# A change to a kernel

A Trainium2 kernel in raw Bass. Each change is traced through the code before it is run; then its result is given, and at the end why.

## The inputs

From the reference program:

~~~python
D_MODEL = 2048
BATCH = 1
SEQ = 256
DEPTH = 2
PLE_DIM = 256
D_A = D_MODEL // 2
A_GROUPS = 8
CONV_A_WIDTH = 31
D_B = D_MODEL // 2
RG_HEADS = 8
RG_HEAD_DIM = D_B // RG_HEADS
CONV_B_WIDTH = 4
RG_C = 8.0
SB_HEADS = 16
SB_HEAD_DIM = D_MODEL // SB_HEADS
BLOCK_Q = 128
D_FF = 4 * D_MODEL
N_EVEN = (DEPTH + 1) // 2
N_ODD = DEPTH // 2
EPS = 1e-6
D_IN_REC = 2 * D_A + 2 * D_B
kernel_name = "hybrid_conformer_rglru_stickbreaking_trunk"
_drawn_inputs = setup_inputs
def setup_inputs(seed: int = 0) -> dict:
    key = jax.random.key(seed)
    ks = jax.random.split(key, 32)
    f32 = jnp.float32
    nrm = lambda k, shape, fan_in: jax.random.normal(k, shape, f32) * (fan_in ** -0.5)
    gain = lambda k, shape: 1.0 + 0.05 * jax.random.normal(k, shape, f32)
    small = lambda k, shape: 0.02 * jax.random.normal(k, shape, f32)
    a_c = jax.random.uniform(ks[16], (N_EVEN, D_B), f32, 0.9, 0.999)
    a0 = a_c ** (1.0 / RG_C)
    rg_lambda = jnp.log(a0) - jnp.log1p(-a0)
    return {
        "x": jax.random.normal(ks[0], (BATCH, SEQ, D_MODEL), f32),
        "p": jax.random.normal(ks[1], (DEPTH, BATCH, SEQ, PLE_DIM), f32),
        "norm_mix_g": gain(ks[2], (DEPTH, D_MODEL)),
        "norm_mlp_g": gain(ks[3], (DEPTH, D_MODEL)),
        "norm_ple_g": gain(ks[4], (DEPTH, D_MODEL)),
        "norm_f_g": gain(ks[5], (D_MODEL,)),
        "w_in_rec": nrm(ks[6], (N_EVEN, D_MODEL, D_IN_REC), D_MODEL),
        "conv_a_w": nrm(ks[7], (N_EVEN, CONV_A_WIDTH, D_A), CONV_A_WIDTH),
        "conv_a_b": small(ks[8], (N_EVEN, D_A)),
        "ln_a_g": gain(ks[9], (N_EVEN, D_A)),
        "ln_a_b": small(ks[10], (N_EVEN, D_A)),
        "conv_b_w": nrm(ks[11], (N_EVEN, CONV_B_WIDTH, D_B), CONV_B_WIDTH),
        "conv_b_b": small(ks[12], (N_EVEN, D_B)),
        "w_rg_a": nrm(ks[13], (N_EVEN, RG_HEADS, RG_HEAD_DIM, RG_HEAD_DIM), RG_HEAD_DIM),
        "b_rg_a": small(ks[14], (N_EVEN, D_B)),
        "w_rg_x": nrm(ks[15], (N_EVEN, RG_HEADS, RG_HEAD_DIM, RG_HEAD_DIM), RG_HEAD_DIM),
        "b_rg_x": small(ks[17], (N_EVEN, D_B)),
        "rg_lambda": rg_lambda,
        "w_out_rec": nrm(ks[18], (N_EVEN, D_A + D_B, D_MODEL), D_A + D_B),
        "w_qkv": nrm(ks[19], (N_ODD, D_MODEL, 3 * D_MODEL), D_MODEL),
        "w_o_attn": nrm(ks[20], (N_ODD, D_MODEL, D_MODEL), D_MODEL),
        "w_mlp_up": nrm(ks[21], (DEPTH, D_MODEL, D_FF), D_MODEL),
        "w_mlp_down": nrm(ks[22], (DEPTH, D_FF, D_MODEL), D_FF),
        "w_ple_proj": nrm(ks[23], (DEPTH, PLE_DIM, D_MODEL), PLE_DIM),
        "w_ple_gate": nrm(ks[24], (DEPTH, D_MODEL, D_MODEL), D_MODEL),
    }
def setup_inputs(seed=0):
    import zlib
    import numpy as np
    out = dict(_drawn_inputs(seed))
    spreads = {}
    factors = {'norm_ple_g': 7.326, 'conv_a_b': 3.157, 'ln_a_b': 6.832, 'b_rg_a': 52.824, 'b_rg_x': 29.04}
    for name, (base, spread) in spreads.items():
        noise = np.random.default_rng([zlib.crc32(name.encode()), seed]).standard_normal(out[name].shape)
        drawn = base * np.exp(spread * noise) if base else spread * noise
        out[name] = __import__('jax').numpy.asarray(drawn.astype(out[name].dtype))
    for name, factor in factors.items():
        out[name] = (out[name] * factor).astype(out[name].dtype)
    return out
~~~

## The kernel

This version passes the check below. Parts that the changes do not touch are left out, as marked.

~~~python
from contextlib import ExitStack
import concourse.bass as bass
from concourse import mybir
P = 128
D = 2048
T = 256
FF = 4 * D
PLE = 256
DA = D // 2
DB = D // 2
CA = 31
CB = 4
DH = 128
NT = D // P
NG = D // T
CHUNK = 1024
NRAW = 4
NSPL = 8
EPS = 1e-6
PAD_A = CA - 1
PAD_B = CB - 1
XRP = PAD_B + T + 1
ALU = mybir.AluOpType
ACT = mybir.ActivationFunctionType
# ... lines 25 to 32 stand in the diff
G_OUTA, C_OUTA = 32, 87
G_MLP0, C_MLP0 = 40, 103
G_GATE0, C_GATE0 = 104, 359
G_QKV, C_QKV = 112, 391
G_PLE1, C_PLE1 = 136, 487
G_OUT1, C_OUT1 = 144, 492
G_MLP1, C_MLP1 = 152, 524
G_GATE1, C_GATE1 = 216, 780
# ... lines 41 to 48 stand in the diff
CONV_A_B = CONV_A_W + 8 * CA
LN_G = CONV_A_B + 8
LN_B = LN_G + 8
CONV_B_W = LN_B + 8
CONV_B_B = CONV_B_W + 8 * CB
RG_BA = CONV_B_B + 8
RG_BX = RG_BA + 8
LAMBDA = RG_BX + 8
NPAR = LAMBDA + 8
def trunk(nc, xT, pT, par, w_in, w_rg_a, w_rg_x, w_out, w_qkv, w_o, w_up, w_down, w_proj, w_gate, outT):
    with ExitStack() as ctx:
        def sb(name, shape, dt=F32):
            return ctx.enter_context(nc.sbuf_tensor(name, shape, dt))
        def sem(name):
            return ctx.enter_context(nc.semaphore(name))
        raw = sb("raw", [P, NRAW, 4, 256])
        spl = sb("spl", [P, NSPL, 4, 2, 256], F32R)
        h = sb("h", [P, NT, T])
        cross = sb("cross", [P, 2, T])
        tv = sb("tv", [P, 2, T])
        nacc = sb("nacc", [P, T])
# ... lines 70 to 76 left out
        onesA = sb("onesA", [P, P])
        epsb = sb("epsb", [P, 1])
# ... lines 79 to 81 left out
        XA = sb("XA", [P, NT, 2, T], F32R)
        with nc.sbuf_tensor("glu", [P, 8, PAD_A + T], F32) as glu, \
                nc.sbuf_tensor("xrp", [P, 2, XRP], F32) as xrp, \
                nc.sbuf_tensor("rest", [P, 8 * 2 * T - 8 * (PAD_A + T) - 2 * XRP], F32), \
                nc.sbuf_tensor("rg", [P, 8, 2, T], F32) as rg:
            pass
        XB = sb("XB", [P, NT, 2, T], F32R)
        with nc.sbuf_tensor("qk0", [P, 2, 2, 2, T], F32R) as qk0, nc.sbuf_tensor("v0", [P, 2, 2, T], F32R) as v0, \
# ... lines 90 to 95 stand in the diff
                nc.sbuf_tensor("dg", [P, NDG, P], F32) as dg, nc.sbuf_tensor("ident", [P, P], F32) as ident:
            pass
        qk1 = sb("qk1", [P, 2, 2, 2, T], F32R)
# ... lines 99 to 102 left out
        ps = ctx.enter_context(nc.psum_tensor("ps", [P, 4, 512], F32))
        Z = ctx.enter_context(nc.psum_tensor("Z", [P, 2, 512], F32))
        O = ctx.enter_context(nc.psum_tensor("O", [P, 2, 512], F32))
        raw_landed = [sem(f"raw_landed{i}") for i in range(NRAW)]
        hi_ready = sem("hi_ready")
        lo_ready = sem("lo_ready")
        chunk_used = sem("chunk_used")
# ... lines 110 to 113 left out
        sum_ready = sem("sum_ready")
# ... lines 115 to 120 left out
        stat_ready = sem("stat_ready")
# ... lines 122 to 133 left out
        glu_ready = sem("glu_ready")
        conv_step = sem("conv_step")
        dg_ready = sem("dg_ready")
        dg_used = sem("dg_used")
        conv_taken = sem("conv_taken")
        xr_step = sem("xr_step")
        xr_hi = sem("xr_hi")
        xr_tiles = sem("xr_tiles")
        gr_scaled = sem("gr_scaled")
        gr_ready = sem("gr_ready")
        rg_done = sem("rg_done")
        rg_cross = sem("rg_cross")
        rg_sum = sem("rg_sum")
        rg_act = sem("rg_act")
        rg_vec = sem("rg_vec")
        ln_part = sem("ln_part")
        ln_stat = sem("ln_stat")
        ln_act = sem("ln_act")
        ln_vec = sem("ln_vec")
# ... lines 153 to 176 left out
        yb_tiles = sem("yb_tiles")
        ya_tiles = sem("ya_tiles")
# ... lines 179 to 183 left out
        def bcast(ap, n):
            return ap.unsqueeze(1).broadcast_to([P, n, ap.shape[-1]])
        def par_col(c):
            return params[:, bass.ds(c, 1)]
# ... lines 188 to 191 left out
        def _(sp):
# ... lines 193 to 196 left out
            def load_group(m, it, w, col, row0=0, rows=(0, 4, 8, 12)):
                for j, r in enumerate(rows):
                    src = w[bass.ds(row0 + r * P, 4 * P), bass.ds(col, 256)]
                    load(m + j, it, src.rearrange("(t p) n -> p t n", p=P))
# ... lines 201 to 221 left out
            for k in range(4):
                sp.dma_start(h[:, 4 * k:4 * k + 4, :], xT[4 * k * P:(4 * k + 4) * P, :].rearrange(
                    "(t p) n -> p t n", p=P)).then_inc(x_landed[k], 16)
                if k == 0:
                    sp.dma_start(params[:, :], par).then_inc(par_landed, 16)
# ... lines 227 to 240 stand in the diff
            half_square(C_OUTB, w_out[0], DA)
            load_ple(C_PLE0, 0)
            half_square(C_OUTA, w_out[0], 0)
# ... lines 244 to 259 left out
        def _(pool):
# ... lines 261 to 271 left out
            pool.affine_select(out=ident[:, :], in_=y2[:, 0:P], compare_op=ALU.is_equal, fill=0.0, base=0,
                               pattern=[[-1, P]], channel_multiplier=1)
            pool.affine_select(out=mask[:, :], in_=tl[:, 1, 0:P], compare_op=ALU.is_gt, fill=0.0, base=0,
# ... lines 275 to 281 stand in the diff
                n_ = len(rows)
                for j in range(n_):
                    if mid is not None and j == n_ // 2:
                        mid()
                    if tiles is not None:
                        pe.wait_ge(*tiles[j])
                    pe.wait_ge(lo_ready, it * 8 + (m + j + 1))
                    w = spl[:, (m + j) % NSPL, :, :, :]
                    for q in range(4):
                        kt = rows[j] + q
                        first, last = j == 0 and q == 0, j == n_ - 1 and q == 3
                        for o in range(2):
                            c = slice(o * P, (o + 1) * P)
                            if tokens_out:
                                pe.matmul(ps[:, b + o, :], x[:, kt, 0, c], w[:, q, :, :], start=first, stop=False)
                                mm = pe.matmul(ps[:, b + o, 0:256], x[:, kt, 1, c], w[:, q, 0, :],
                                               start=False, stop=last)
                            else:
# ... lines 300 to 306 stand in the diff
                    pe.wait_ge(rstd_ready, n)
                mm = pe.matmul(Z[:, 0, 0:256], onesD[:, :], nacc[:, :], start=True, stop=True)
                if columns:
                    for t in range(2):
                        mm = pe.matmul(Z[:, 0, 256 + t:257 + t], nacc[:, t * P:(t + 1) * P], onesD[:, 0:1],
                                       start=False, stop=True, skip_group_check=True)
                mm.then_inc(stat_ready, 1)
            def after_res(f):
                return [(res_tiles, f + 2 * j + 2) for j in range(4)]
# ... lines 316 to 390 left out
            def after_norm(g, m, x, f_in, norm):
                first_pair(g, m, x, f_in, norm)
                with pe.Fori(1, 4) as i:
# ... lines 394 to 452 stand in the diff
                g, m = G_QKV + 3 * s, C_QKV + 12 * s
                gemm(g, i * 6, m, i * 3, XB, after_res(24) if first else None)
                if first:
                    stats(3, columns=True)
                gemm(g + 1, i * 6, m + 4, i * 3, XB, mid=None if first else lambda: suffix_sums(s - 1, i))
                gemm(g + 2, i * 6, m + 8, i * 3, XB, tokens_out=True,
                     mid=None if first else lambda: values(s - 1, i, (s - 1) % 2))
# ... lines 460 to 474 left out
        def _(act):
            def copy(out, in_, scale=1.0):
                return act.activation(out, in_, ACT.Copy, scale=scale)
            def split(m, it=0):
                if m < CHUNKS:
                    act.wait_ge(raw_landed[m % NRAW], it * (16 * 8 // NRAW) + 16 * (m // NRAW + 1))
                    if counts(m - NSPL + 1, it):
                        act.wait_ge(chunk_used, it * 8 + (m - NSPL + 1))
                    copy(spl[:, m % NSPL, :, 0, :], raw[:, m % NRAW, :, :]).then_inc(hi_ready, 1)
# ... lines 484 to 489 stand in the diff
                act.wait_ge(*ready)
                b = 2 * (g % 2)
                copy(cross[:, :, :], ps[:, b:b + 2, 256:512]).then_inc(cross_copied, 1)
            def group_done(m, it):
                return chunk_used, it * 8 + (m + 4)
            def norm(n, columns=False):
                act.wait_ge(stat_ready, n + 1)
                r = act.activation(rB[:, :], Z[:, 0, 0:256], ACT.Sqrt, bias=epsb[:, :])
                if columns:
                    r = act.activation(rC[:, :], Z[:, 0, 256:258], ACT.Sqrt, bias=epsb[:, :])
                r.then_inc(root_ready, 1)
# ... lines 501 to 583 left out
            act.activation(small[:, 1, :], small[:, 0, :], ACT.Exp, scale=-1.0).then_inc(lam_exp, 1)
            for f in range(8):
                if f >= 1:
                    act.wait_ge(sq_folded, 2 * f)
# ... lines 588 to 626 stand in the diff
            def rg_tanh():
                for t in range(8):
                    r = act.activation(mlt[:, t, :], rg[:, t, 0, :], ACT.Tanh, scale=lamc[:, t:t + 1])
                r.then_inc(rg_act, 1)
# ... lines 631 to 638 stand in the diff
            rg_tanh()
            split(C_GLU + NSPL + 2)
            split(C_GLU + NSPL + 3)
            take_cross(G_GLU, 0, group_done(C_GLU, 0))
            act.wait_ge(rg_vec, 3)
            act.activation(mlt[:, :, :], mlt[:, :, :], ACT.Sqrt).then_inc(rg_act, 1)
            period(C_GLU + 4, 0)
            take_cross(G_GLU + 1, 0, group_done(C_GLU + 4, 0))
# ... lines 647 to 698 stand in the diff
                    period(m, i, 2)
                    take_cross(G_OUTA + s, i * 4, (chunk_used, i * 8 + (m + 2)))
                    residual(i * 4 + (H_OUTA + s), i * 8 + 2 * s, 1, XA)
            mlp(G_MLP0, C_MLP0, 0, H_MLP0, 1, XB, 2, XA)
            gates(G_GATE0, C_GATE0, 0, H_GATE0, 2, 3, XB)
            def soft_exp(pr, i):
                act.wait_ge(z_ready, i * 2 + (pr + 1))
                act.activation(te[:, :, :], Z[:, :, 0:384], ACT.Abs).then_inc(z_abs, 1)
                act.wait_ge(z_abs, i * 2 + (pr + 1))
                act.activation(te[:, :, :], te[:, :, :], ACT.Exp, scale=-1.0).then_inc(z_exp, 1)
                act.wait_ge(z_exp, i * 2 + (pr + 1))
                act.activation(te[:, :, :], te[:, :, :], ACT.Ln, bias=1.0).then_inc(z_log, 1)
            def soft_round(pr, i):
                act.wait_ge(soft_ready, i * 2 + (pr + 1))
                copy(ws[:, :, 0, :], tl[:, :, :]).then_inc(soft_hi, 1)
            def weights_exp(pr, i):
                act.wait_ge(logw_cut, i * 2 + (pr + 1))
                act.activation(tl[:, :, :], te[:, :, :], ACT.Exp).then_inc(w_exp, 1)
            def weights_round(pr, i):
                act.wait_ge(w_ready, i * 2 + (pr + 1))
                copy(ws[:, :, 0, :], tl[:, :, :]).then_inc(w_hi, 1)
            def out_round(pr, i):
                act.wait_ge(o_ready, i * 2 + (pr + 1))
# ... lines 722 to 728 stand in the diff
                        steps[q](s - 1, i)
                    split(m + NSPL + q, i * 3)
                take_cross(g, i * 6, group_done(m, i * 3))
# ... lines 732 to 735 left out
                copy(out, tv[:, :, :]).then_inc(qk_hi, 1)
# ... lines 737 to 758 left out
        def _(dve):
            def split(m, it=0):
                if m < CHUNKS:
                    dve.wait_ge(hi_ready, it * 8 + (m + 1))
# ... lines 763 to 768 stand in the diff
            def lo_of(X, t0, n, v):
                return dve.tensor_tensor(X[:, bass.ds(t0, n), 1, :], v, X[:, bass.ds(t0, n), 0, :].bitcast(F32),
                                         ALU.subtract)
            def take_sum(g, gi, out=None):
                b = 2 * (g % 2)
                dve.wait_ge(cross_copied, gi + (g + 1))
                dve.tensor_tensor(tv[:, :, :] if out is None else out, cross[:, :, :], ps[:, b:b + 2, 0:256],
                                  ALU.add).then_inc(sum_ready, 1)
            def scaled(g, gi, out, done):
                dve.wait_ge(sum_ready, gi + (g + 1))
                dve.tensor_tensor(out, tv[:, :, :], bcast(rB[:, :], 2), ALU.mult).then_inc(done, 1)
            def norm(n, columns=False):
                dve.wait_ge(root_ready, n + 1)
                r = dve.reciprocal(rB[:, :], rB[:, :])
                if columns:
                    r = dve.reciprocal(rC[:, :], rC[:, :])
                r.then_inc(rstd_ready, 1)
                dve.wait_ge(rstd_ready, n + 1)
# ... lines 787 to 914 left out
            def short_conv(c):
                for n in range(2 * CB):
# ... lines 917 to 920 left out
                    o = pp[:, bass.ds(t, 1), :]
                    if k == 0:
                        r = dve.tensor_scalar(o, x, w, par_col(t + CONV_B_B), ALU.mult, ALU.add)
# ... lines 924 to 958 stand in the diff
                dve.wait_ge(glu_ready, c + 1)
# ... lines 960 to 978 stand in the diff
            for t in range(8):
                r = dve.tensor_tensor_scan(rg[:, t, 0, :], dec[:, t, :], rg[:, t, 1, :], 0.0, ALU.mult, ALU.add)
            r.then_inc(rg_vec, 1)
            split(C_GLU + 4 + NSPL + 2)
            dve.wait_ge(rg_vec, 5)
# ... lines 984 to 1045 stand in the diff
                    period(C_OUTA + 2 * s, i, 2)
                    take_sum(G_OUTA + s, i * 4)
                    dve.wait_ge(sum_ready, i * 4 + (G_OUTA + s + 1))
# ... lines 1049 to 1053 left out
            def keep_earlier_keys(done):
                d = tl[:, :, :].rearrange("p e (b n) -> p e b n", n=P)[:, :, 0:3:2, :]
                dve.tensor_tensor(d, d, mask[:, :].unsqueeze(1).unsqueeze(1).broadcast_to([P, 2, 2, P]),
                                  ALU.mult).then_inc(done, 1)
            def soft_sum(pr, i):
# ... lines 1059 to 1063 left out
            def soft_rest(pr, i):
# ... lines 1065 to 1067 left out
            def weights_cut(pr, i):
                dve.wait_ge(logw_ready, i * 2 + (pr + 1))
                dve.tensor_scalar(te[:, :, :], z, 0.0, None, ALU.min).then_inc(logw_cut, 1)
            def weights_mask(pr, i):
                dve.wait_ge(w_exp, i * 2 + (pr + 1))
                keep_earlier_keys(w_ready)
            def weights_rest(pr, i):
                dve.wait_ge(w_hi, i * 2 + (pr + 1))
                dve.tensor_tensor(ws[:, :, 1, :], tl[:, :, :], ws[:, :, 0, :].bitcast(F32),
                                  ALU.subtract).then_inc(w_split, 1)
            def out_rest(pr, i):
                dve.wait_ge(o_hi, i * 2 + (pr + 1))
# ... lines 1080 to 1086 stand in the diff
                        steps[q](s - 1, i)
                    split(m + NSPL + q, i * 3)
                take_sum(g, i * 6)
                if first and part == 0:
                    norm(3, columns=True)
                dve.wait_ge(sum_ready, i * 6 + (g + 1))
                if part == 0:
                    dve.scalar_tensor_tensor(out=tv[:, :, :], in0=tv[:, :, :], scalar=float(DH) ** -0.5,
                                             in1=bcast(rB[:, :], 2), op0=ALU.mult, op1=ALU.mult).then_inc(qk_scaled, 1)
                elif part == 1:
                    dve.tensor_tensor(tv[:, :, :], tv[:, :, :], bcast(rB[:, :], 2), ALU.mult).then_inc(qk_scaled, 1)
# ... lines 1098 to 1102 left out
                X = vv[s] if part == 2 else qk[s][:, part, :, :, :]
# ... lines 1104 to 1158 left out
~~~

## The check

Each version is built for the chip and then run in the instruction-level simulator with its race detector on. The run must end, and the outputs must be finite and agree with the reference within bounds. A version can fail by a data race, a semaphore race, a deadlock, NaN or inf, wrong values, a read of memory that it has not written, or a refusal by the build. The simulator fills memory that was never written with NaN and refuses most reads of bytes that still belong to an earlier tile.

## Change 1, to the kernel above

~~~diff
--- before.py
+++ after.py
@@ -25,8 +25,8 @@
 F32 = mybir.dt.float32
 F32R = mybir.dt.float32r
 AX_X = mybir.AxisListType.X
-G_REC, C_REC = 0, 0
-C_RG = 32
+G_REC, C_REC = 0, 2
+C_RG = 8
 G_GLU, C_GLU = 8, 34
 G_OUTB, C_OUTB = 16, 66
 G_PLE0, C_PLE0 = 24, 82
@@ -41,8 +41,8 @@
 CHUNKS = 812
 H_OUTB, H_OUTA, H_MLP0, H_GATE0, H_OUT1, H_MLP1, H_GATE1 = 0, 8, 16, 48, 56, 64, 96
 NDG = 14
-CSTEPS = CA + 1
-PRE, PER_HALF = 3, 14
+CA_PE = 24
+CSTEPS = 39
 LAM_STEPS = 17
 GAIN = 0
 CONV_A_W = GAIN + 7 * NT
@@ -90,6 +90,8 @@
                 nc.sbuf_tensor("te", [P, 2, 384], F32) as te:
             pass
         pp = sb("pp", [P, NT, T])
+        with nc.sbuf_tensor("wrg", [P, 2, 4, 2, 256], F32R) as wrg:
+            pass
         with nc.sbuf_tensor("mlt", [P, 8, T], F32) as mlt, nc.sbuf_tensor("dec", [P, 8, T], F32) as dec:
             pass
         with nc.sbuf_tensor("y", [P, 8, T], F32) as y, nc.sbuf_tensor("y2", [P, T], F32) as y2, \
@@ -227,14 +229,14 @@
                 src = w_in[0, k * 4 * P:(k + 1) * 4 * P, 2 * DA:2 * DA + 256]
                 load(k, 0, src.rearrange("(t p) n -> p t n", p=P))
             load_group(4, 0, w_in[0], 2 * DA + DB)
-            with sp.Fori(1, 4) as i:
-                load_group(C_REC, i, w_in[0], i * 256 + 2 * DA)
-                load_group(C_REC + 4, i, w_in[0], i * 256 + 2 * DA + DB)
             for j, w in enumerate((w_rg_a, w_rg_x)):
                 m = C_RG + j
                 sp.wait_ge(lo_ready, m - NRAW + 1)
                 dst = raw[:, m % NRAW, :, :].rearrange("p a (b n) -> p (a b) n", b=2)
                 sp.dma_start(dst, w[0].rearrange("h i j -> i h j")).then_inc(raw_landed[m % NRAW], 16)
+            with sp.Fori(1, 4) as i:
+                load_group(C_REC, i, w_in[0], i * 256 + 2 * DA)
+                load_group(C_REC + 4, i, w_in[0], i * 256 + 2 * DA + DB)
             with sp.Fori(0, 4) as i:
                 load_group(C_GLU, i, w_in[0], i * 256)
                 load_group(C_GLU + 4, i, w_in[0], i * 256 + DA)
@@ -275,7 +277,7 @@
                                pattern=[[1, P]], channel_multiplier=-1).then_inc(consts_ready, 1)
         @block.tensor
         def _(pe):
-            def gemm(g, gi, m, it, x, tiles=None, rows=(0, 4, 8, 12), tokens_out=False, mid=None):
+            def gemm(g, gi, m, it, x, tiles=None, rows=(0, 4, 8, 12), tokens_out=False, mid=None, releases=1):
                 b = 2 * (g % 2)
                 if counts(g - 1, gi):
                     pe.wait_ge(sum_ready, gi + (g - 1))
@@ -300,7 +302,7 @@
                                 pe.matmul(ps[:, b + o, :], w[:, q, 0, c], x[:, kt, :, :], start=first, stop=False)
                                 mm = pe.matmul(ps[:, b + o, 0:256], w[:, q, 1, c], x[:, kt, 0, :],
                                                start=False, stop=last)
-                    mm.then_inc(chunk_used, 1)
+                    mm.then_inc(chunk_used, releases if j == n_ - 1 else 1)
             def stats(n, columns=False):
                 pe.wait_ge(sq_folded, 16 * (n + 1))
                 if n > 0:
@@ -394,59 +396,57 @@
                     for s in range(2):
                         gemm(g + s, i * 2, m + 4 * s, i, x)
             pe.wait_ge(consts_ready, 1)
-            gemm(G_REC, 0, C_REC, 0, XA, after_res(0))
-            gemm(G_REC + 1, 0, C_REC + 4, 0, XA, mid=lambda: stats(0))
-            with pe.Fori(1, 4) as i:
+            gemm(G_REC, 0, 0, 0, XA, after_res(0))
+            gemm(G_REC + 1, 0, 4, 0, XA, mid=lambda: stats(0), releases=3)
+            def rg_head(pair, j):
+                B = (Z, O)[j]
+                if j == 0:
+                    pe.wait_ge(xr_tiles, pair + 1)
+                if pair > 0:
+                    pe.wait_ge(rg_sum, 2 * pair + j - 1)
+                for a in range(2):
+                    x, w = XB[:, 8 + 2 * pair + j, :, :], wrg[:, a, pair, :, j * P:(j + 1) * P]
+                    pe.matmul(B[:, a, :], w[:, 0, :], x, start=True, stop=False)
+                    mm = pe.matmul(B[:, a, 0:256], w[:, 1, :], x[:, 0, :], start=False, stop=True)
+                mm.then_inc(rg_done, 1)
+            pe.wait_ge(lo_ready, C_RG + 2)
+            for i in range(1, 4):
                 for s in range(2):
-                    gemm(G_REC + s, i * 2, C_REC + 4 * s, i, XA)
-            pe.wait_ge(lo_ready, C_RG + 2)
-            for t in range(8):
-                B = (Z, O)[t % 2]
-                if t % 2 == 0:
-                    pe.wait_ge(xr_tiles, t // 2 + 1)
-                if t >= 2:
-                    pe.wait_ge(rg_sum, t - 1)
-                for a in range(2):
-                    w = spl[:, (C_RG + a) % NSPL, t // 2, :, (t % 2) * P:(t % 2 + 1) * P]
-                    pe.matmul(B[:, a, :], w[:, 0, :], XB[:, 8 + t, :, :], start=True, stop=False)
-                    mm = pe.matmul(B[:, a, 0:256], w[:, 1, :], XB[:, 8 + t, 0, :], start=False, stop=True)
-                if t < 7:
-                    mm.then_inc(rg_done, 1)
-                else:
-                    mm.then_inc(chunk_used, 2)
-            def conv(pair, count, tap, slots, first=False):
-                if first:
+                    gemm(G_REC + 2 * i + s, 0, C_REC + 8 * i + 4 * s, 0, XA)
+                    rg_head(i - 1, s)
+            rg_head(3, 0)
+            rg_head(3, 1)
+            def conv(pair, count, tap, n):
+                if tap == 0:
                     pe.wait_ge(glu_ready, pair + 1)
-                for k, slot in enumerate(slots):
+                for k in range(tap, tap + n):
                     pe.wait_ge(dg_ready, count + (k + 1))
-                    pe.matmul(O[:, 0, 0:256], dg[:, slot, :], glu[:, bass.ds(pair * 2 + 1, 1), bass.ds(tap + k, T)],
-                              start=first and k == 0, stop=False, skip_group_check=True).then_inc(dg_used, 1)
+                    pe.matmul(O[:, 0, 0:256], dg[:, k % NDG, :], glu[:, bass.ds(pair * 2 + 1, 1), k:k + T],
+                              start=(k == 0), stop=(k == CA_PE - 1), skip_group_check=True).then_inc(dg_used, 1)
             gemm(G_GLU, 0, C_GLU, 0, XA)
             pe.wait_ge(rg_sum, 8)
             gemm(G_GLU + 1, 0, C_GLU + 4, 0, XA)
             with pe.Fori(1, 4) as c:
-                def taps(tap, n):
-                    conv(c - 1, c * CA + (tap - CA), tap, [k % NDG for k in range(tap, tap + n)], tap == 0)
-                gemm(G_GLU, c * 2, C_GLU, c, XA, mid=lambda: taps(0, 8))
-                taps(8, 8)
-                gemm(G_GLU + 1, c * 2, C_GLU + 4, c, XA, mid=lambda: taps(16, 8))
-                taps(24, 7)
-            done = 3 * CA
-            def out_half(g, m, rows, tiles, taps=None):
-                with pe.Fori(0, 2) as i:
-                    for s in range(4):
-                        gemm(g + s, i * 4, m + 2 * s, i, XB, tiles, rows)
-                        if taps is not None:
-                            a, b = taps[s], taps[s + 1]
-                            conv(3, i * PER_HALF + (done + PRE + a), i * PER_HALF + (PRE + a),
-                                 [k % 7 for k in range(a, b)])
-            conv(3, done, 0, range(7, 7 + PRE), True)
-            out_half(G_OUTB, C_OUTB, (8, 12), [(yb_tiles, 1)] * 2, (0, 4, 7, 11, 14))
+                for s in range(2):
+                    def taps(tap):
+                        conv(c - 1, c * CA_PE - CA_PE, tap, 6)
+                    gemm(G_GLU + s, c * 2, C_GLU + 4 * s, c, XA, mid=lambda: taps(12 * s))
+                    taps(12 * s + 6)
+            def ln_mean(n):
+                pe.wait_ge(ln_part, n)
+                pe.matmul(Z[:, 0, 0:256], onesA[:, :], nacc[:, :], start=True, stop=True).then_inc(ln_stat, 1)
+            for s in range(NG):
+                gemm(G_OUTB + s, 0, C_OUTB + 2 * s, 0, XB, [(yb_tiles, 1)] * 2, (8, 12))
+                if s < 4:
+                    conv(3, 3 * CA_PE, 6 * s, 6)
+                if s == 4:
+                    ln_mean(1)
+                if s == 6:
+                    ln_mean(2)
             ple(G_PLE0, C_PLE0, 0, range(8))
-            for n in range(2):
-                pe.wait_ge(ln_part, n + 1)
-                pe.matmul(Z[:, 0, 0:256], onesA[:, :], nacc[:, :], start=True, stop=True).then_inc(ln_stat, 1)
-            out_half(G_OUTA, C_OUTA, (0, 4), [(ya_tiles, 1)] * 2)
+            with pe.Fori(0, 2) as i:
+                for s in range(4):
+                    gemm(G_OUTA + s, i * 4, C_OUTA + 2 * s, i, XB, [(ya_tiles, 1), (ya_tiles, 2)], (0, 4))
             mlp(G_MLP0, C_MLP0, XA, XB, 8, 1, 0)
             after_norm(G_GATE0, C_GATE0, XA, 16, 2)
             def pair(s, i, first):
@@ -484,6 +484,10 @@
             def period(m, it, k=4):
                 for q in range(k):
                     split(m + NSPL + q, it)
+            def split_rg(j):
+                m = C_RG + j
+                act.wait_ge(raw_landed[m % NRAW], 16 * (m // NRAW + 1))
+                copy(wrg[:, j, :, 0, :], raw[:, m % NRAW, :, :]).then_inc(hi_ready, 1)
             def take_cross(g, gi, ready):
                 if counts(g, gi):
                     act.wait_ge(sum_ready, gi + g)
@@ -588,39 +592,55 @@
                 squares(2 * f)
                 if f % 2 == 1:
                     split(4 + f // 2)
-            def rec_pair(c, first):
-                period(C_REC, c)
-                take_cross(G_REC, c * 2, group_done(C_REC, c))
-                if first:
-                    norm(0)
+            def round_x(c):
                 act.wait_ge(xr_step, c * 9 + 9)
                 copy(XB[:, bass.ds(c * 2 + 8, 2), 0, :], pp[:, bass.ds(c * 2, 2), :]).then_inc(xr_hi, 1)
-                period(C_REC + 4, c)
-                take_cross(G_REC + 1, c * 2, group_done(C_REC + 4, c))
+            def gelu_gate(c):
                 act.wait_ge(gr_scaled, c + 1)
                 act.activation(pp[:, bass.ds(c * 2 + 8, 2), :], tv[:, :, :], ACT.Gelu_apprx_tanh).then_inc(gr_ready, 1)
-            rec_pair(0, True)
-            with act.Fori(1, 4) as c:
-                rec_pair(c, False)
-            for t in range(8):
-                B = (Z, O)[t % 2]
-                if t < 7:
-                    act.wait_ge(rg_done, t + 1)
-                else:
-                    act.wait_ge(chunk_used, C_RG + 2)
-                if t == 0:
-                    act.wait_ge(sum_ready, G_GLU)
-                else:
-                    act.wait_ge(rg_sum, t)
-                copy(cross[:, :, :], B[:, :, 256:512]).then_inc(rg_cross, 1)
-            period(C_RG, 0, 2)
-            act.wait_ge(rg_sum, 8)
-            def rg_sigmoid(a, bias):
-                for t in range(8):
-                    r = act.activation(rg[:, t, a, :], rg[:, t, a, :], ACT.Sigmoid, bias=par_col(bias + t))
+            def head_cross(pair, j, sums):
+                act.wait_ge(rg_done, pair * 2 + (j + 1))
+                act.wait_ge(*sums)
+                copy(cross[:, :, :], (Z, O)[j][:, :, 256:512]).then_inc(rg_cross, 1)
+            def head_sigmoids(pair):
+                act.wait_ge(rg_sum, pair * 2 + 2)
+                for j in range(2):
+                    for a, bias in enumerate((RG_BA, RG_BX)):
+                        o = rg[:, bass.ds(pair * 2 + j, 1), a, :]
+                        r = act.activation(o, o, ACT.Sigmoid, bias=par_col(pair * 2 + (bias + j)))
                 r.then_inc(rg_act, 1)
+            def rec_pair(c):
+                period(C_REC, c)
+                if not isinstance(c, int):
+                    act.wait_ge(rg_sum, c * 2 - 2)
+                take_cross(G_REC, c * 2, group_done(C_REC, c))
+                round_x(c)
+                head_cross(c - 1, 0, (sum_ready, c * 2 + 1))
+                period(C_REC + 4, c)
+                act.wait_ge(rg_sum, c * 2 - 1)
+                take_cross(G_REC + 1, c * 2, group_done(C_REC + 4, c))
+                gelu_gate(c)
+                head_cross(c - 1, 1, (sum_ready, c * 2 + 2))
+                head_sigmoids(c - 1)
+            for j in range(2):
+                split_rg(j)
+            for m in (10, 11):
+                split(m)
+            take_cross(G_REC, 0, (chunk_used, 4))
+            norm(0)
+            round_x(0)
+            for m in range(12, 18):
+                split(m)
+            take_cross(G_REC + 1, 0, (chunk_used, 8))
+            gelu_gate(0)
+            rec_pair(1)
+            with act.Fori(2, 4) as c:
+                rec_pair(c)
+            head_cross(3, 0, (rg_sum, 6))
+            head_cross(3, 1, (rg_sum, 7))
+            head_sigmoids(3)
             def rg_exp():
-                act.wait_ge(rg_act, 1)
+                act.wait_ge(rg_act, 4)
                 act.wait_ge(lam_chain, LAM_STEPS)
                 for t in range(8):
                     act.activation(dec[:, t, :], rg[:, t, 0, :], ACT.Exp, scale=nlamc[:, t:t + 1])
@@ -631,8 +651,6 @@
             def glu_gate(c):
                 act.wait_ge(glu_scaled, c + 1)
                 act.activation(tv[:, :, :], tv[:, :, :], ACT.Sigmoid).then_inc(glu_sig, 1)
-            rg_sigmoid(0, RG_BA)
-            rg_sigmoid(1, RG_BX)
             split(C_GLU + NSPL)
             rg_exp()
             split(C_GLU + NSPL + 1)
@@ -647,52 +665,50 @@
             glu_gate(0)
             act.wait_ge(rg_vec, 6)
             copy(XB[:, 8:16, 0, :], pp[:, 0:8, :]).then_inc(rg_act, 1)
-            def tap_matrices(pair, count, tap, n, slot):
-                for k in range(n):
-                    if tap + k >= NDG:
+            def tap_matrices(pair, count, tap, n):
+                if tap == 0 and (not isinstance(pair, int) or pair > 0):
+                    act.wait_ge(dg_used, count)
+                for k in range(tap, tap + n):
+                    if k >= NDG:
                         act.wait_ge(dg_used, count + (k + 1 - NDG))
-                    act.activation(dg[:, (slot + k) % NDG, :], ident[:, :], ACT.Copy,
-                                   scale=par_col((pair * 2 + 1) * CA + (tap + CONV_A_W + k))).then_inc(dg_ready, 1)
-            def take_conv(pair):
-                act.wait_ge(dg_used, pair * CA + CA)
-                act.activation(y[:, bass.ds(pair * 2 + 1, 1), :], O[:, 0:1, 0:256], ACT.Identity,
-                               bias=par_col(pair * 2 + (1 + CONV_A_B))).then_inc(conv_taken, 1)
-            with act.Fori(1, 4) as c:
-                for g, m, tap in ((G_GLU, C_GLU, 0), (G_GLU + 1, C_GLU + 4, 16)):
-                    for q in range(4):
-                        a, b = tap + 4 * q, min(tap + 4 * q + 4, CA)
-                        tap_matrices(c - 1, c * CA + (a - CA), a, b - a, a)
-                        split(m + NSPL + q, c)
-                    take_cross(g, c * 2, group_done(m, c))
+                    act.activation(dg[:, k % NDG, :], ident[:, :], ACT.Copy,
+                                   scale=par_col((pair * 2 + 1) * CA + (CONV_A_W + k))).then_inc(dg_ready, 1)
+            def glu_pair(c):
+                for q in range(8):
+                    tap_matrices(c - 1, c * CA_PE - CA_PE, 3 * q, 3)
+                    split(C_GLU + NSPL + q, c)
+                    if q % 4 == 3:
+                        take_cross(G_GLU + q // 4, c * 2, group_done(C_GLU + q - 3, c))
                 glu_gate(c)
-                take_conv(c - 1)
-            done = 3 * CA
-            tap_matrices(3, done, 0, PRE, 7)
-            with act.Fori(0, 2) as i:
-                for s, (a, b) in enumerate(((0, 4), (4, 7), (7, 11), (11, 14))):
-                    for k in range(a, b):
-                        act.wait_ge(dg_used, i * PER_HALF + (done + PRE + k - 6))
-                        act.activation(dg[:, k % 7, :], ident[:, :], ACT.Copy,
-                                       scale=par_col(i * PER_HALF + (7 * CA + CONV_A_W + PRE + k))
-                                       ).then_inc(dg_ready, 1)
-                    period(C_OUTB + 2 * s, i, 2)
-                    take_cross(G_OUTB + s, i * 4, (chunk_used, i * 8 + (C_OUTB + 2 * s + 2)))
-            take_conv(3)
+            glu_pair(1)
+            with act.Fori(2, 4) as c:
+                glu_pair(c)
             def ple_cross(g, m, layer, units):
                 for u in units:
                     take_cross(g + u, 0, (ple_done, 7 * layer + u + 1) if u < 7 else (chunk_used, m + 5))
-            ple_cross(G_PLE0, C_PLE0, 0, range(8))
+            for s in range(NG):
+                if s < 4:
+                    tap_matrices(3, 3 * CA_PE, 6 * s, 6)
+                period(C_OUTB + 2 * s, 0, 2)
+                take_cross(G_OUTB + s, 0, (chunk_used, C_OUTB + 2 * s + 2))
+                if s == 5:
+                    act.wait_ge(ln_vec, 1)
+                    act.activation(dec[:, :, :], y[:, :, :], ACT.Square).then_inc(ln_act, 1)
+            act.wait_ge(ln_stat, 2)
+            act.activation(nacc[:, :], Z[:, 0, 0:256], ACT.Sqrt, bias=epsb[:, :]).then_inc(ln_act, 1)
+            ple_cross(G_PLE0, C_PLE0, 0, range(3))
+            for k in range(2):
+                act.wait_ge(ln_vec, 3 + k)
+                for t in range(4 * k, 4 * k + 4):
+                    r = act.activation(y[:, t, :], y[:, t, :], ACT.Silu, scale=par_col(LN_G + t), bias=par_col(LN_B + t))
+                    if t == 4 * k + 1:
+                        ple_cross(G_PLE0, C_PLE0, 0, (3 + 2 * k,))
+                r.then_inc(ln_act, 1)
+                act.wait_ge(ln_act, 3 + 2 * k)
+                copy(XB[:, 4 * k:4 * k + 4, 0, :], y[:, 4 * k:4 * k + 4, :]).then_inc(ln_act, 1)
+                ple_cross(G_PLE0, C_PLE0, 0, (4 + 2 * k,))
+            ple_cross(G_PLE0, C_PLE0, 0, (7,))
             period(C_PLE0, 0, 5)
-            act.wait_ge(ln_vec, 1)
-            act.activation(dec[:, :, :], y[:, :, :], ACT.Square).then_inc(ln_act, 1)
-            act.wait_ge(ln_stat, 2)
-            act.activation(tv[:, 0, :], Z[:, 0, 0:256], ACT.Sqrt, bias=epsb[:, :]).then_inc(ln_act, 1)
-            act.wait_ge(ln_vec, 3)
-            for t in range(8):
-                r = act.activation(y[:, t, :], y[:, t, :], ACT.Silu, scale=par_col(LN_G + t), bias=par_col(LN_B + t))
-            r.then_inc(ln_act, 1)
-            act.wait_ge(ln_act, 3)
-            copy(XB[:, 0:8, 0, :], y[:, :, :]).then_inc(ln_act, 1)
             with act.Fori(0, 2) as i:
                 for s in range(4):
                     m = C_OUTA + 2 * s
@@ -722,7 +738,7 @@
                 copy(XA[:, bass.ds(i * 4 + 2 * pr, 2), 0, :], O[:, :, 0:256]).then_inc(o_hi, 1)
             def qkv(part, s, i, first=False):
                 g, m = G_QKV + 3 * s + part, C_QKV + 12 * s + 4 * part
-                steps = ((None, soft_exp, soft_round, None), (None, None, weights_exp, weights_round),
+                steps = ((soft_exp, soft_round, None, None), (None, None, weights_exp, weights_round),
                          (None, None, None, out_round))[part]
                 for q in range(4):
                     if steps[q] is not None and not first:
@@ -763,6 +779,12 @@
                     s = spl[:, m % NSPL, :, :, :]
                     dve.tensor_tensor(s[:, :, 1, :], raw[:, m % NRAW, :, :], s[:, :, 0, :].bitcast(F32),
                                       ALU.subtract).then_inc(lo_ready, 1)
+            def split_rg(j):
+                m = C_RG + j
+                dve.wait_ge(hi_ready, m + 1)
+                s = wrg[:, j, :, :, :]
+                dve.tensor_tensor(s[:, :, 1, :], raw[:, m % NRAW, :, :], s[:, :, 0, :].bitcast(F32),
+                                  ALU.subtract).then_inc(lo_ready, 1)
             def period(m, it, k=4):
                 for q in range(k):
                     split(m + NSPL + q, it)
@@ -924,35 +946,50 @@
                     else:
                         r = dve.scalar_tensor_tensor(out=o, in0=x, scalar=w, in1=o, op0=ALU.mult, op1=ALU.add)
                     r.then_inc(xr_step, 1)
-            def rec_pair(c, first):
-                period(C_REC, c)
-                if not first:
-                    dve.wait_ge(gr_ready, c)
+            def x_value(c):
                 take_sum(G_REC, c * 2)
-                if first:
+                if isinstance(c, int) and c == 0:
                     norm(0)
                 scaled(G_REC, c * 2, xrp[:, :, PAD_B:PAD_B + T], xr_step)
                 short_conv(c)
                 dve.wait_ge(xr_hi, c + 1)
                 lo_of(XB, c * 2 + 8, 2, pp[:, bass.ds(c * 2, 2), :]).then_inc(xr_tiles, 1)
-                period(C_REC + 4, c)
+            def gate_value(c):
                 take_sum(G_REC + 1, c * 2)
                 scaled(G_REC + 1, c * 2, tv[:, :, :], gr_scaled)
-            rec_pair(0, True)
+            def head_sum(pair, j):
+                dve.wait_ge(rg_cross, pair * 2 + (j + 1))
+                dve.tensor_tensor(rg[:, bass.ds(pair * 2 + j, 1), :, :], cross[:, :, :].unsqueeze(1),
+                                  (Z, O)[j][:, :, 0:256].unsqueeze(1), ALU.add).then_inc(rg_sum, 1)
+            def rec_pair(c):
+                period(C_REC, c)
+                dve.wait_ge(gr_ready, c)
+                x_value(c)
+                head_sum(c - 1, 0)
+                period(C_REC + 4, c)
+                gate_value(c)
+                head_sum(c - 1, 1)
+            for j in range(2):
+                split_rg(j)
+            for m in (10, 11):
+                split(m)
+            x_value(0)
+            for m in range(12, 18):
+                split(m)
+            gate_value(0)
             with dve.Fori(1, 4) as c:
-                rec_pair(c, False)
-            for t in range(8):
-                B = (Z, O)[t % 2]
-                dve.wait_ge(rg_cross, t + 1)
-                dve.tensor_tensor(rg[:, t, :, :], cross[:, :, :], B[:, :, 0:256], ALU.add).then_inc(rg_sum, 1)
-            period(C_RG, 0, 2)
+                rec_pair(c)
+            head_sum(3, 0)
+            head_sum(3, 1)
             def glu_value(c):
                 take_sum(G_GLU, c * 2)
                 scaled(G_GLU, c * 2, glu[:, bass.ds(c * 2, 2), PAD_A:], glu_val)
                 dve.wait_ge(glu_val, c + 1)
-            def glu_gate(c):
+            def glu_gate(c, meanwhile=None):
                 take_sum(G_GLU + 1, c * 2)
                 scaled(G_GLU + 1, c * 2, tv[:, :, :], glu_scaled)
+                if meanwhile is not None:
+                    meanwhile()
                 dve.wait_ge(glu_sig, c + 1)
                 gl = glu[:, bass.ds(c * 2, 2), PAD_A:]
                 dve.tensor_tensor(gl, gl, tv[:, :, :], ALU.mult).then_inc(glu_ready, 1)
@@ -960,19 +997,19 @@
             r_, i_ = rg[:, :, 0, :], rg[:, :, 1, :]
             dve.wait_ge(gr_ready, 4)
             split(C_GLU + NSPL)
-            dve.wait_ge(rg_act, 2)
+            dve.wait_ge(rg_act, 4)
             dve.tensor_tensor(i_, i_, pp[:, 0:8, :], ALU.mult).then_inc(rg_vec, 1)
             split(C_GLU + NSPL + 1)
             split(C_GLU + NSPL + 2)
-            dve.wait_ge(rg_act, 3)
+            dve.wait_ge(rg_act, 5)
             dve.tensor_tensor(r_, dec[:, :, :], dec[:, :, :], ALU.mult).then_inc(rg_vec, 1)
+            split(C_GLU + NSPL + 3)
             dve.wait_ge(rg_vec, 2)
             dve.scalar_tensor_tensor(out=mlt[:, :, :], in0=r_, scalar=1.0, in1=mlt[:, :, :],
                                      op0=ALU.add, op1=ALU.mult).then_inc(rg_vec, 1)
-            split(C_GLU + NSPL + 3)
             glu_value(0)
             split(C_GLU + 4 + NSPL)
-            dve.wait_ge(rg_act, 4)
+            dve.wait_ge(rg_act, 6)
             dve.tensor_tensor(i_, i_, mlt[:, :, :], ALU.mult).then_inc(rg_vec, 1)
             split(C_GLU + 4 + NSPL + 1)
             dve.wait_ge(rg_vec, 4)
@@ -984,62 +1021,87 @@
             dve.tensor_tensor(pp[:, 0:8, :], r_, pp[:, 8:16, :], ALU.mult).then_inc(rg_vec, 1)
             split(C_GLU + 4 + NSPL + 3)
             glu_gate(0)
-            dve.wait_ge(rg_act, 5)
+            dve.wait_ge(rg_act, 7)
             lo_of(XB, 8, 8, pp[:, 0:8, :]).then_inc(yb_tiles, 1)
-            def conv(pair, base, n0, n1):
-                yt, y2t = y[:, bass.ds(pair * 2, 1), :], y2[:, :].unsqueeze(1)
-                for n in range(n0, n1):
+            def conv(pair, base, q):
+                first, y2t, second = y[:, bass.ds(pair * 2, 1), :], y2[:, :].unsqueeze(1), y[:, bass.ds(pair * 2 + 1, 1), :]
+                def step(n):
+                    return n + n // 4
+                if q == 0:
+                    dve.wait_ge(glu_ready, pair + 1)
+                for n in range(4 * q, 4 * q + 4):
+                    o = (first, y2t)[n % 2]
+                    if n < CA:
+                        x, w = glu[:, bass.ds(pair * 2, 1), n:n + T], par_col(pair * (2 * CA) + (CONV_A_W + n))
+                    if n >= 2:
+                        dve.wait_ge(conv_step, base + step(n - 2 if n < CA else n - 1) + 1)
                     if n == 0:
-                        dve.wait_ge(glu_ready, pair + 1)
-                    if n >= 2:
-                        dve.wait_ge(conv_step, base + (n - 1 if n < CA else n))
-                    if n == CA:
-                        r = dve.tensor_tensor(yt, yt, y2t, ALU.add)
+                        r = dve.tensor_scalar(o, x, w, par_col(pair * 2 + CONV_A_B), ALU.mult, ALU.add)
+                    elif n == 1:
+                        r = dve.tensor_scalar(o, x, w, None, ALU.mult)
+                    elif n < CA:
+                        r = dve.scalar_tensor_tensor(out=o, in0=x, scalar=w, in1=o, op0=ALU.mult, op1=ALU.add)
                     else:
-                        x = glu[:, bass.ds(pair * 2, 1), n:n + T]
-                        w = par_col(pair * (2 * CA) + (CONV_A_W + n))
-                        if n == 0:
-                            r = dve.tensor_scalar(yt, x, w, par_col(pair * 2 + CONV_A_B), ALU.mult, ALU.add)
-                        elif n == 1:
-                            r = dve.tensor_scalar(y2t, x, w, None, ALU.mult)
-                        else:
-                            o = (yt, y2t)[n % 2]
-                            r = dve.scalar_tensor_tensor(out=o, in0=x, scalar=w, in1=o, op0=ALU.mult, op1=ALU.add)
+                        r = dve.tensor_tensor(first, first, y2t, ALU.add)
                     r.then_inc(conv_step, 1)
-                    if n == CA:
-                        dve.wait_ge(conv_step, base + CSTEPS)
+                if q < 7:
+                    k = CA_PE + q
+                    x, w = glu[:, bass.ds(pair * 2 + 1, 1), k:k + T], par_col(pair * (2 * CA) + (CONV_A_W + CA + k))
+                    if q == 0:
+                        r = dve.tensor_scalar(second, x, w, par_col(pair * 2 + (1 + CONV_A_B)), ALU.mult, ALU.add)
+                    else:
+                        dve.wait_ge(conv_step, base + 5 * q)
+                        r = dve.scalar_tensor_tensor(out=second, in0=x, scalar=w, in1=second, op0=ALU.mult, op1=ALU.add)
+                    r.then_inc(conv_step, 1)
+                else:
+                    dve.wait_ge(conv_step, base + CSTEPS)
+            def conv_end(pair):
+                dve.wait_ge(dg_used, pair * CA_PE + CA_PE)
+                second = y[:, bass.ds(pair * 2 + 1, 1), :]
+                dve.tensor_tensor(second, second, O[:, 0:1, 0:256], ALU.add).then_inc(conv_taken, 1)
             with dve.Fori(1, 4) as c:
                 for q in range(8):
-                    conv(c - 1, c * CSTEPS - CSTEPS, 4 * q, 4 * q + 4)
+                    conv(c - 1, c * CSTEPS - CSTEPS, q)
                     split(C_GLU + NSPL + q, c)
                     if q == 3:
                         glu_value(c)
-                glu_gate(c)
-            for s in range(8):
+                glu_gate(c, lambda: conv_end(c - 1))
+            def ple_sums(g, units):
+                for u in units:
+                    take_sum(g + u, 0, pp[:, 2 * u:2 * u + 2, :])
+            for s in range(NG):
                 for q in range(2):
-                    conv(3, 3 * CSTEPS, 4 * s + 2 * q, 4 * s + 2 * q + 2)
+                    if s < 4:
+                        conv(3, 3 * CSTEPS, 2 * s + q)
                     split(C_OUTB + 2 * s + q + NSPL)
                 take_sum(G_OUTB + s, 0)
                 dve.wait_ge(sum_ready, G_OUTB + s + 1)
                 add_h(H_OUTB + s, 2 * s, first=True)
-            dve.wait_ge(conv_taken, 4)
-            dve.wait_ge(stat_ready, 1)
-            dve.tensor_reduce(nacc[:, :], y[:, :, :].rearrange("p t n -> p n t"), AX_X, ALU.add).then_inc(ln_part, 1)
-            def ple_sums(g, units):
-                for u in units:
-                    take_sum(g + u, 0, pp[:, 2 * u:2 * u + 2, :])
-            ple_sums(G_PLE0, range(8))
+                if s == 3:
+                    conv_end(3)
+                    dve.wait_ge(conv_taken, 4)
+                    dve.tensor_reduce(nacc[:, :], y[:, :, :].rearrange("p t n -> p n t"), AX_X,
+                                      ALU.add).then_inc(ln_part, 1)
+                elif s == 4:
+                    dve.wait_ge(ln_stat, 1)
+                    dve.tensor_tensor(y[:, :, :], y[:, :, :], bcast(Z[:, 0, 0:256], 8), ALU.subtract).then_inc(ln_vec, 1)
+                elif s == 5:
+                    dve.wait_ge(ln_act, 1)
+                    dve.tensor_reduce(nacc[:, :], dec[:, :, :].rearrange("p t n -> p n t"), AX_X,
+                                      ALU.add).then_inc(ln_part, 1)
+            dve.wait_ge(ln_act, 2)
+            dve.reciprocal(nacc[:, :], nacc[:, :]).then_inc(ln_vec, 1)
+            dve.wait_ge(ln_vec, 2)
+            for k in range(2):
+                yk = y[:, 4 * k:4 * k + 4, :]
+                dve.tensor_tensor(yk, yk, bcast(nacc[:, :], 4), ALU.mult).then_inc(ln_vec, 1)
+            ple_sums(G_PLE0, range(4))
+            for k in range(2):
+                dve.wait_ge(ln_act, 4 + 2 * k)
+                lo_of(XB, 4 * k, 4, y[:, 4 * k:4 * k + 4, :]).then_inc(ya_tiles, 1)
+                ple_sums(G_PLE0, (4 + 2 * k, 5 + 2 * k))
             period(C_PLE0, 0, 5)
-            dve.wait_ge(ln_stat, 1)
-            dve.tensor_tensor(y[:, :, :], y[:, :, :], bcast(Z[:, 0, 0:256], 8), ALU.subtract).then_inc(ln_vec, 1)
-            dve.wait_ge(ln_act, 1)
-            dve.tensor_reduce(nacc[:, :], dec[:, :, :].rearrange("p t n -> p n t"), AX_X, ALU.add).then_inc(ln_part, 1)
-            dve.wait_ge(ln_act, 2)
-            dve.reciprocal(tv[:, 0, :], tv[:, 0, :]).then_inc(ln_vec, 1)
-            dve.wait_ge(ln_vec, 2)
-            dve.tensor_tensor(y[:, :, :], y[:, :, :], bcast(tv[:, 0, :], 8), ALU.mult).then_inc(ln_vec, 1)
-            dve.wait_ge(ln_act, 4)
-            lo_of(XB, 0, 8, y[:, :, :]).then_inc(ya_tiles, 1)
+            dve.wait_ge(ln_vec, 4)
             clear(1)
             with dve.Fori(0, 2) as i:
                 for s in range(4):
@@ -1080,7 +1142,7 @@
                 lo_of(XA, i * 4 + 2 * pr, 2, O[:, :, 0:256]).then_inc(att_tiles, 1)
             def qkv(part, s, i, first=False):
                 g, m = G_QKV + 3 * s + part, C_QKV + 12 * s + 4 * part
-                steps = ((None, None, soft_sum, soft_rest), (None, None, weights_cut, weights_mask),
+                steps = ((soft_sum, soft_rest, None, None), (None, None, weights_cut, weights_mask),
                          (weights_rest, None, None, out_rest))[part]
                 for q in range(4):
                     if steps[q] is not None and not first:
~~~

### Trace

1. Hunks, in order.
- Constants: `C_REC` 0→2, `C_RG` 32→8, `CA_PE` 24, `CSTEPS` 39.
- SBUF: `wrg` [P,2,4,2,256] before `mlt`/`dec`.
- SP: gate weights become chunks 8 and 9.
- PE: `releases`, `rg_head` in Z and O between REC groups, 24 taps in O, OUTB unrolled with `ln_mean`.
- ACT: `split_rg`, `head_cross`, `head_sigmoids`, `glu_pair`, LayerNorm inside OUTB and PLE.
- DVE: `split_rg`, `head_sum`, seven taps of the second tile, `conv_end`, LayerNorm on `nacc`.
- Attention: `soft_*` steps one or two slots earlier.

2. Chunks. The first groups use 0..7, the gates 8 and 9, and pair i starts at 2+8i: 10, 18, 26; GLU starts at 34. ACT splits 10..17 explicitly, then `period(C_REC, c)` gives 18..25, 26..33, 34..41, and `C_GLU + NSPL` is 42. No chunk is missed. Raw slot 0 for chunk 8 waits for `16 * (8//4+1)` = 48, its third landing. SP waits lo_ready 5 for it. Chunk 18 waits 32+48 = 80, its slot's fifth landing.

3. `releases=3` takes chunk_used from 7 to 10. Chunk 10 waits 3, chunk 15 waits 8, chunk 16 waits 9, chunk 18 waits 11. Chunks 8 and 9 occupy no spl slot. `take_cross(G_REC + 1, 0, (chunk_used, 8))` is met by 10, after the last matmul. Closed.

4. Heads. c=1: `take_cross` waits chunk_used 14, behind `gelu_gate(0)`'s wait for gr_scaled 1, which follows sum_ready 2; `head_cross(0, 0, ...)` waits rg_done 1 and sum_ready 3; the next take_cross waits rg_sum 1. The tail waits rg_sum 6 and 7. Thus `cross` has one owner at a time. PE pair 1 waits rg_sum 1 for Z and 2 for O. Pair 3, j=1 waits 6. Pair 0 reuses Z after stats(0): xr_tiles 1 follows norm(0). No cycle: gemm g4 needs sum_ready 3, which does not depend on head 1.

5. Is rg over XB damaged? glu, xrp and rest make 16 KiB, rg another 16 KiB, and XB 32 KiB on the same base, so rg[t] is XB[8+t]. `head_sum` writes rg[t] after `rg_cross`, which follows that head's rg_done. Closed. Shapes agree: [P,1,2,256] on all three operands. The sigmoid column is pair*2+bias+j.

6. rg_act: four sigmoid incs, tanh 5, sqrt 6, copy 7. DVE waits 4, 5, 6, 7, each the old number plus two. rg_vec is unchanged.

7. Convolution. step(n)=n+n//4: for n=2 the wait is 1, for n=4 it is 3, for n=31 it is step(30)+1 = 38, and the total is 35+4 = 39. Second tile: q=1 waits base+5. PE has taps 0..23 and DVE 24..30, with the bias once. dg slot k%14 waits count+k-13. c=1, q=5 needs dg_used 4 while PE has issued taps up to 11; chunk 55 waits chunk_used 48, which PE gives before its second mid. O restart: `conv_end(c - 1)` is issued before the DVE multiply that gives glu_ready c+1, which PE awaits. No deadlock. OUTB s=3, k=23 waits 72+10, met by 12 taps after s=1.

8. LayerNorm. ln_part 1 at DVE s=3, ln_stat 1 at PE s=4, ln_vec 1 at DVE s=4, ln_act 1 at ACT s=5, ln_part 2 at DVE s=5, PE at s=6. ACT gives ln_act 2 (sqrt), 3, 4, 5, 6; DVE waits 2, 4, 6. ln_vec 3 and 4 follow the multiplies. Unit 5's cross needs sum 4, which DVE does after ln_act 4; unit 7's needs sum 6, after ln_act 6. `nacc` is cleared behind `ln_vec` 4. ya_tiles 1 and 2 match rows 0 and 4. The removed stat_ready wait is covered through norm(0).

9. Attention: the first two steps move forward in part 0. Its four chunks are already split, so PE can proceed. The PE line raising z_ready is left out.

10. Bytes of wrg: 2*4*2*256*4 = 16384. The `with` holding it ends in `pass`, so mlt/dec and then y/y2/dg/ident start at the same base. y takes 0..8191, y2 8192..9215, dg 9216..16383, ident from 16384. ident survives. wrg[:,1,0,0,:] is 8192..9215, exactly y2.

11. Who touches y2 early? Pool: `pool.affine_select(out=ident[:, :], in_=y2[:, 0:P], ...)`, bytes 8192..8703. Its completion reaches others through the last `.then_inc(consts_ready, 1)`. Before the change, the first printed writers of this region were the tanh/exp outputs, after rg_sum 8.

12. Now `split_rg(1)` does `act.wait_ge(raw_landed[m % NRAW], 16 * (m // NRAW + 1))` and then `copy(wrg[:, j, :, 0, :], ...)`, with no chunk_used wait. Is ACT behind Pool some other way? raw_landed[1] at 48 follows SP's lo_ready 6, from DVE, from hi_ready, from ACT's splits 0..5. Those have no chunk_used wait, since m-NSPL+1 ≤ 0 up to chunk 7. The printed square loop waits sq_folded. Nothing from PE enters: ACT's first PE wait is `split(10)` with chunk_used 3, after both split_rg calls. So on the printed lines the Pool read and the ACT write are unordered. Left-out ACT, DVE and Pool lines could hold a consts wait; none is printed.

13. Consequence: on a schedule where ACT comes first, ident takes weight values; otherwise values are right, but nothing orders the pair and a race detector reports it.

14. Releasing wrg: mlt and dec are written after rg_sum 8, which follows rg_done 8. Closed.

15. Weighing: chunk numbering, head exchange, taps and LayerNorm counts close. The remaining fault is the `wrg` write over `y2` before any printed wait covers Pool's read. It is met early, before any later effect. The forecast is a data race, with doubt only from unseen lines.

Verdict before the run: it fails with a data race (chance of passing: 42 in 100).

### Result

The version passed the check.

## Why change 1 passed

A near version failed with a data race:

~~~text
PsumBankConflict: PSUM bank conflict (core 0): PE WRITE(O) and the earlier DVE READ(O) both use PSUM bank 6, partitions 0-31, and nothing orders them: the earlier instruction is DVE instruction #235 and engine PE is only synchronized with DVE instructions through #234.
Prior Instruction I-11334 : DVE TensorTensor wait:S[dg_used]>=R[DVE_tmp_11331] out=[dt.float32@y_set:R[DVE_tmp_10711][[2048, 128], [1, 256]]] in=[dt.float32@y_set:R[DVE_tmp_10711][[2048, 128], [1, 256]], dt.float32@O_set:[[1024, 128], [1, 256]]] op=AluOpType.add  update:S[conv_taken]++1
[cut]
~~~

From that version to this one:

~~~diff
--- before.py
+++ after.py
@@ -986,7 +986,9 @@
                 scaled(G_GLU, c * 2, glu[:, bass.ds(c * 2, 2), PAD_A:], glu_val)
                 dve.wait_ge(glu_val, c + 1)
-            def glu_gate(c):
+            def glu_gate(c, meanwhile=None):
                 take_sum(G_GLU + 1, c * 2)
                 scaled(G_GLU + 1, c * 2, tv[:, :, :], glu_scaled)
+                if meanwhile is not None:
+                    meanwhile()
                 dve.wait_ge(glu_sig, c + 1)
                 gl = glu[:, bass.ds(c * 2, 2), PAD_A:]
@@ -1064,6 +1066,5 @@
                     if q == 3:
                         glu_value(c)
-                glu_gate(c)
-                conv_end(c - 1)
+                glu_gate(c, lambda: conv_end(c - 1))
             def ple_sums(g, units):
                 for u in units:
~~~

The tightest spot is PSUM `O`, which carries one pair's 24 taps and is then restarted with `start=(k == 0)` for the next pair. Before tap 0 PE's `conv` waits for `dg_ready`, which ACT raises, and at `pe.wait_ge(glu_ready, pair + 1)`, which is its only wait there on a DVE increment. No printed PE line waits on `conv_taken`.

So DVE's read of `O` in `conv_end(c - 1)` must precede, on DVE, the multiply that raises `glu_ready` to c+1. `glu_gate(c, lambda: conv_end(c - 1))` does that: `meanwhile()` runs ahead of `dve.tensor_tensor(gl, gl, tv[:, :, :], ALU.mult).then_inc(glu_ready, 1)`.

In the near version `conv_end` came after `glu_gate(c)`. The message shows the result: DVE #235, the add that updates `conv_taken`, is not covered, because PE is synchronized only through #234, likely the `glu_ready` multiply. The rule comes from the message: a semaphore raised by a DVE compute instruction covers DVE instructions up to that one, so a later read is open. The Trainium skill calls VectorE's queue strict FIFO, which agrees with the order used.

The head exchange through `cross`, Z and O, the chunk counts and the LayerNorm counts also hold, as traced.

On a chip. No chip run of this version is shown, and a pass in the simulator leaves that open.

The trace in hindsight. Steps 13 and 15 went wrong; the facts of steps 11 and 12 stand as statements about the printed lines. The overlap is real by the printed shapes: `wrg[:, 1, 0, 0, :]` and `y2` both occupy bytes 8192 to 9215 of that region. But step 13 went from the missing printed wait of step 12 to "nothing orders the pair".

The run reported no race, so an order exists on the path, likely in a wait that is not printed; which one cannot be named. The printed code showed that the claim was not established: omitted ACT and DVE lines stand ahead of `split_rg(1)`, and the printed lines lead to it through `hi_ready`, `lo_ready`, `raw_landed` and `sq_folded` exchanges with engines whose early streams are partly omitted. Step 12 noted this and step 15 still made it the forecast.

Step 7 was right, and it found the place that the near version breaks: it put `conv_end(c - 1)` before the `glu_ready` multiply. The recounted chunk, tap, `rg_act` and `ln_act` numbers hold.

To carry over. When a PSUM bank is restarted for the next round, check that its last reader is, or stands on its own engine before, the compute instruction or drain whose increment the restarting engine awaits, directly or through another engine. A missing order across omitted lines is an open question, not a found race.
